# A change to a kernel

A Trainium2 kernel in Tile. Each change is traced through the code before it is run; then its result is given, and at the end why.

## The inputs

From the reference program:

~~~python
D_MODEL = 1024
BATCH = 1
SEQ = 256
DEPTH = 2
CHUNK = 64
N_META = 16
SSM_WIDTH = D_MODEL // 2
SSM_GROUP = 16
N_SSM_GROUPS = SSM_WIDTH // SSM_GROUP
SSM_STATE = 64
HEAD_DIM = 64
ATTN_HEADS = (D_MODEL // 2) // HEAD_DIM
ATTN_WIDTH = ATTN_HEADS * HEAD_DIM
Q_BLOCK = 128
D_FF = 2816
N_BRANCH = 2
RMS_EPS = 1e-6
DT_MIN, DT_MAX = 1e-3, 1e-1
IN_WIDTH = SSM_WIDTH + 3 * ATTN_WIDTH + ATTN_HEADS + N_BRANCH * D_MODEL
kernel_name = "hybrid_s5_fox_macaron_meta"
~~~

The reference program's inputs, by name, type and shape:

~~~text
x: float32 [1, 256, 1024]
meta: float32 [16, 1024]
g_ffn1: float32 [2, 1024]
w1_gate: float32 [2, 1024, 2816]
w1_up: float32 [2, 1024, 2816]
w1_down: float32 [2, 2816, 1024]
g_mix: float32 [2, 1024]
w_in: float32 [2, 1024, 4104]
b_gate: float32 [2, 2048]
b_f: float32 [2, 8]
ssm_a_re: float32 [2, 32, 64]
ssm_a_im: float32 [2, 32, 64]
ssm_log_dt: float32 [2, 32]
ssm_b_re: float32 [2, 32, 64, 16]
ssm_b_im: float32 [2, 32, 64, 16]
ssm_c_re: float32 [2, 32, 16, 64]
ssm_c_im: float32 [2, 32, 16, 64]
ssm_d: float32 [2, 512]
w_glu: float32 [2, 512, 1024]
w_br_a: float32 [2, 512, 1024]
w_br_b: float32 [2, 512, 1024]
w_o: float32 [2, 1024, 1024]
g_ffn2: float32 [2, 1024]
w2_gate: float32 [2, 1024, 2816]
w2_up: float32 [2, 1024, 2816]
w2_down: float32 [2, 2816, 1024]
g_final: float32 [1024]
~~~

## The kernel

This version passes the check below. Parts that the changes do not touch are left out, as marked.

~~~python
import numpy as np
import concourse.bacc as bacc
import concourse.bass as bass
import concourse.tile as tile
from concourse import bass_utils, mybir
F32 = mybir.dt.float32
F32R = mybir.dt.float32r
I32 = mybir.dt.int32
AF = mybir.ActivationFunctionType
ALU = mybir.AluOpType
AX = mybir.AxisListType
PSUM = bass.MemoryType.PSUM
P = 128
D = 1024
KD = D // P
SEQ = 256
NMETA = 16
T = SEQ + NMETA
DFF = 2816
NF = DFF // P
DEPTH = 2
HEADS = 8
HD = 64
NJ = 16
TS = T // 2
EPS = 1e-6
LEAD = 4
RAW = 5
SMALL = 200
FFN_BUDGET = 800.0
QKV_BUDGET = 1400.0
GATE_BUDGET = 3000.0
LATE_BUDGET = 2200.0
EARLY_B = 0
LATE_GATES = 8
MID = 4
BLOCK = 1024
MASKED = -float(2.0 ** 100)
O_U, O_Q, O_K, O_V, O_F, O_G = 0, 512, 1024, 1536, 2048, 2056
MAGIC = 12582912.0
TOKB = ((0, NMETA), (NMETA, P), (NMETA + P, P))
PCOL = {}
def _pcols():
    n = 0
    for name, w in (("g1", KD), ("gm", KD), ("g2", KD), ("bg", 16), ("bf", 1), ("d", 4)):
        for l in range(DEPTH):
            PCOL[name, l] = n
            n += w
    PCOL["gf", 0] = n
    n += KD
    for name in ("are", "aim", "ldt"):
        PCOL[name, 0] = n
        n += DEPTH * NJ
    return n
NPAR = _pcols()
C_ID, C_LO, C_HI, C_MASK, C_SELP, C_SELM = 0, 128, 129, 0, 128, 136
NCONST, NCONSTR = 130, 144
def layer_units():
    ffn = [KD * P] * (2 * NF) + [8 * P, 8 * P, 6 * P] * KD
    mix = [KD * P] * 33 + [KD * P] * (4 + 4 + 4 + 8)
    return ffn + mix + ffn
def plan():
    units = layer_units() * DEPTH
    blocks, where, off = [], [], 0
    for i, w in enumerate(units):
        if i > 4 and blocks and blocks[-1][1] + w <= BLOCK:
            blocks[-1][1] += w
        else:
            blocks.append([off, w])
        where.append((len(blocks) - 1, blocks[-1][1] - w, w))
        off += w
    return blocks, where, off
BLOCKS, WHERE, NCOL = plan()
class Slots:
    def __init__(self, pool, tag, n, shape):
        self.pool, self.tag, self.shape = pool, tag, shape
        self.free, self.held, self.count = list(range(n)), {}, 0
    def take(self, dt=F32):
        i = self.free.pop(0)
        self.count += 1
        t = self.pool.tile(self.shape, dt, tag=f"{self.tag}{i}", name=f"{self.tag}{i}_{self.count}", bufs=1)
        self.held[id(t)] = (i, t)
        return t
    def give(self, *tiles):
        for t in tiles:
            self.free.append(self.held.pop(id(t))[0])
class Tiles:
    def __init__(self, slots, n, dt=F32):
        self.slots = slots
        self.t = [slots.take(dt) for _ in range((n + 3) // 4)]
    def __call__(self, i, n=1):
        t = self.t[i // 4]
        return t[:, i % 4] if n == 1 else t[:, i % 4 : i % 4 + n]
    def give(self):
        self.slots.give(*self.t)
class Weights:
    def __init__(self, nc, pool, dram):
        self.nc, self.pool, self.dram = nc, pool, dram
        self.raw, self.part = {}, {}
        self.nb = self.nh = self.nl = self.nu = 0
    def load(self):
        if self.nb >= len(BLOCKS):
            return
        off, w = BLOCKS[self.nb]
        t = self.pool.tile([P, BLOCK], F32, tag="raw", name=f"raw{self.nb}", bufs=RAW)
        src = self.dram[off * P : (off + w) * P].rearrange("(p n) -> p n", p=P)
        self.nc.sync.dma_start(t[:, :w], src)
        self.raw[self.nb] = t
        self.nb += 1
    def high(self):
        i, nc = self.nh, self.nc
        if i >= len(WHERE):
            return
        b, c, w = WHERE[i]
        while self.nb <= min(b + RAW - 1, len(BLOCKS) - 1):
            self.load()
        r = self.raw[b][:, c : c + w]
        hi = self.pool.tile([P, D], F32R, tag="wh", name=f"wh{i}", bufs=LEAD + 1)
        nc.scalar.copy(hi[:, :w], r)
        self.part[i] = (hi, r)
        self.nh += 1
    def low(self):
        i, nc = self.nl, self.nc
        if i >= len(WHERE):
            return
        w = WHERE[i][2]
        hi, r = self.part[i]
        lo = self.pool.tile([P, D], F32R, tag="wl", name=f"wl{i}", bufs=LEAD)
        nc.vector.tensor_sub(lo[:, :w], r, hi[:, :w].bitcast(F32))
        self.part[i] = (hi, lo)
        self.nl += 1
    def take(self):
        hi, lo = self.part.pop(self.nu)
        self.nu += 1
        return hi, lo
def body(tc, nc, ins, out):
    v, s, pe = nc.vector, nc.scalar, nc.tensor
    with (
        tc.tile_pool(name="const", bufs=1) as cp,
        tc.tile_pool(name="w", bufs=1) as wp,
        tc.tile_pool(name="m4", bufs=1) as mp,
        tc.tile_pool(name="tmp", bufs=1) as tp,
        tc.tile_pool(name="ps", bufs=1, space=PSUM) as pp,
        tc.tile_pool(name="b2", bufs=1, space=PSUM) as bp,
        tc.manual_schedule(),
    ):
        names = iter(range(10**6))
        halves = Slots(mp, "m", 17, [P, 4, T])
        banks = Slots(pp, "ps", 6, [P, 512])
        temps = Slots(tp, "t", 6, [P, T])
        bank, tmp = banks.take, temps.take
        def big(n, dt=F32):
            return Tiles(halves, n, dt)
        def buf(tag, bufs, shape, dt=F32):
            return tp.tile(shape, dt, tag=tag, name=f"{tag}{next(names)}", bufs=bufs)
        W = Weights(nc, wp, ins["wts"])
        h = cp.tile([P, KD, T], F32, name="h")
        par = cp.tile([P, NPAR], F32, name="par")
        con = cp.tile([P, NCONST], F32, name="con")
        nc.scalar.dma_start(par, ins["par"])
        W.load()
        for d in range(0, KD, 2):
            nc.sync.dma_start(h[:, d : d + 2], ins["hT"][:, d : d + 2])
        nc.gpsimd.dma_start(con, ins["con"])
        ident = con[:, C_ID : C_ID + P]
        ones = cp.tile([P, P], F32, name="ones")
        v.memset(ones, 1.0)
        eps = cp.tile([P, 1], F32, name="eps")
        v.memset(eps, EPS)
        acc = cp.tile([P, T], F32, name="acc")
        rstd = cp.tile([P, T], F32, name="rstd")
        def pc(name, l, i=0, n=1):
            c = PCOL[name, l] + i
            return par[:, c : c + n]
        state = {"tick": 0, "bg": None, "credit": 0.0, "budget": FFN_BUDGET}
        queue, tails, mids = [], [], []
        tail = tails.append
        def later(n, fn):
            queue.append((state["tick"] + n, fn))
        def due(limit):
            while True:
                for i, (t, fn) in enumerate(queue):
                    if t <= limit:
                        queue.pop(i)
                        fn()
                        break
                else:
                    return
        def background(all_of_it=False):
            g = state["bg"]
            state["credit"] = min(state["credit"], 0.0) + state["budget"]
            while g is not None and (all_of_it or state["credit"] > 0):
                c = next(g, None)
                if c is None:
                    state["bg"] = g = None
                elif c < 0:
                    return
                else:
                    state["credit"] -= c
        def tick():
            state["tick"] += 1
            W.high()
            due(state["tick"])
            W.low()
            background()
            while tails:
                tails.pop(0)()
        def flush():
            due(10**9)
            while tails:
                tails.pop(0)()
        def finish_background():
            while state["bg"] is not None or mids:
                background(True)
                for fn in [mids.pop(0) for _ in range(len(mids))]:
                    fn()
                due(state["tick"] + 1)
        def unit(ps, hi, lo, c0, ks, xh, xl, k0, t0, first=True, last=True, l0=0):
            n = T - t0
            ks = range(ks) if isinstance(ks, int) else ks
            for i in ks:
                if len(mids) and i == MID:
                    for fn in [mids.pop(0) for _ in range(len(mids))]:
                        fn()
                a, b = hi[:, c0 + i * P : c0 + (i + 1) * P], lo[:, c0 + i * P : c0 + (i + 1) * P]
                mh, ml = xh(k0 + i)[:, t0:], xl(l0 + k0 + i)[:, t0:]
                pe.matmul(ps[:, :n], lhsT=a, rhs=mh, start=first and i == ks[0], stop=False)
                pe.matmul(ps[:, :n], lhsT=a, rhs=ml, start=False, stop=False)
                pe.matmul(ps[:, :n], lhsT=b, rhs=mh, start=False, stop=last and i == ks[-1])
        def group(specs, early, kts, xh, xl, t0, l0=0):
            for ps, hi, lo, c0 in specs:
                unit(ps, hi, lo, c0, early, xh, xl, 0, t0, True, False, l0)
            for ps, hi, lo, c0 in specs:
                unit(ps, hi, lo, c0, range(early, kts), xh, xl, 0, t0, False, True, l0)
        def split(hi, lo, x, then=None, when=None):
            s.copy(hi, x)
            def low():
                v.tensor_sub(lo, x, hi.bitcast(F32))
                if then is not None:
                    then()
            if when is None:
                later(1, low)
            else:
                when(low)
        def norm_in(d, gname, l, hh, hl, t0):
            x, g = h[:, d, t0:], pc(gname, l, d)
            a, b = hh(d)[:, t0:], hl(d)[:, t0:]
            s.activation(a, x, AF.Copy, scale=g)
            def low():
                v.scalar_tensor_tensor(b, x, g, a.bitcast(F32), ALU.mult, ALU.subtract)
            later(1, low)
        def square(d, t0):
            q = acc if d == 0 else tmp()
            s.activation(q[:, t0:], h[:, d, t0:], AF.Square)
            def add():
                v.tensor_add(acc[:, t0:], acc[:, t0:], q[:, t0:])
                temps.give(q)
            if d:
                later(1, add)
        def norm_scale(t0):
            ps = bank()
            pe.matmul(ps[:, : T - t0], lhsT=ones, rhs=acc[:, t0:], start=True, stop=True)
            r = tmp()
            s.activation(r[:, t0:], ps[:, : T - t0], AF.Sqrt, bias=eps, scale=1.0 / D)
            v.reciprocal(rstd[:, t0:], r[:, t0:])
            temps.give(r)
            banks.give(ps)
        def ffn(hh, hl, t0, finish, opening=None):
            n = T - t0
            ah, al = big(NF, F32R), big(NF, F32R)
            for f in range(NF):
                pg, pu = bank(), bank()
                if f == 0:
                    group([(pg, *W.take(), 0), (pu, *W.take(), 0)], KD - 1, KD, hh, hl, t0)
                    if opening is None:
                        norm_scale(t0)
                    else:
                        opening()
                    tick()
                else:
                    unit(pg, *W.take(), 0, KD, hh, hl, 0, t0)
                    tick()
                    unit(pu, *W.take(), 0, KD, hh, hl, 0, t0)
                if f == 1 and opening is not None:
                    norm_scale(t0)
                def e1(pg=pg, pu=pu, f=f):
                    x, y = tmp(), tmp()
                    v.tensor_mul(x[:, :n], pg[:, :n], rstd[:, t0:])
                    s.activation(y[:, :n], x[:, :n], AF.Silu)
                    temps.give(x)
                    banks.give(pg)
                    def e2():
                        v.tensor_mul(y[:, :n], y[:, :n], pu[:, :n])
                        banks.give(pu)
                        s.copy(ah(f)[:, t0:], y[:, :n])
                        def e3():
                            v.tensor_sub(al(f)[:, t0:], y[:, :n], ah(f)[:, t0:].bitcast(F32))
                            temps.give(y)
                        later(1, e3)
                    later(1, e2)
                later(3 if f == 0 and opening is not None else 1, e1)
                tick()
            hh.give()
            hl.give()
            for d in range(KD):
                ps = bank()
                if d == 0:
                    flush()
                for c, kts in enumerate((8, 8, 6)):
                    unit(ps, *W.take(), 0, kts, ah, al, 8 * c, t0, c == 0, c == 2)
                    tick()
                def e(ps=ps, d=d):
                    t = tmp()
                    v.tensor_mul(t[:, t0:], ps[:, :n], rstd[:, t0:])
                    banks.give(ps)
                    v.scalar_tensor_tensor(h[:, d, t0:], t[:, t0:], 0.5, h[:, d, t0:], ALU.mult, ALU.add)
                    temps.give(t)
                    finish(d)
                later(1, e)
            ah.give()
            al.give()
            flush()
        N2 = DEPTH * NJ
        ssm = {n: cp.tile([P, N2], F32, name=f"ssm_{n}") for n in ("mag", "er", "ei", "kr", "ki")}
        def small(name):
            return tp.tile([P, N2], F32, tag=f"s_{name}", name=f"s_{name}{next(names)}", bufs=1)
        def exp_small(dst, x, a, n, r):
            v.tensor_scalar(a, x, 88.0, -87.0, ALU.min, ALU.max)
            yield SMALL
            v.tensor_scalar(n, a, 1.4426950408889634, MAGIC, ALU.mult, ALU.add)
            yield SMALL
            v.tensor_scalar(n, n, MAGIC, None, ALU.subtract)
# ... lines 333 to 342 left out
            i = tp.tile([P, N2], I32, tag="s_i", name=f"s_i{next(names)}", bufs=1)
# ... lines 344 to 347 left out
        def ssm_setup():
# ... lines 349 to 391 left out
            yield SMALL
            v.scalar_tensor_tensor(sn, mag, -1.0, sn, ALU.add, ALU.add)
            yield SMALL
            v.tensor_mul(dt, mag, ei)
# ... lines 396 to 401 left out
            yield SMALL
            v.reciprocal(a, a)
            yield SMALL
            v.tensor_mul(kr, sn, are)
# ... lines 406 to 412 left out
            v.tensor_mul(ki, dt, are)
            yield SMALL
            v.tensor_mul(n, sn, aim)
            yield SMALL
            v.tensor_sub(ki, ki, n)
            yield SMALL
            v.tensor_mul(ki, ki, a)
            yield SMALL
        E = cp.tile([P, 2, NJ, TS + 1], F32, name="E")
        Bm = cp.tile([P, 2, 4, P], F32, name="Bm")
        Cx = cp.tile([P, 4, NJ, 32], F32, name="Cx")
        Dg = cp.tile([P, 4, P], F32, name="Dg")
        def ssm_tables(l):
            js = slice(l * NJ, (l + 1) * NJ)
            nc.gpsimd.dma_start(Bm, ins["B"][l])
            cslot = halves.take()
            Cm = cslot.rearrange("p a t -> p (a t)")[:, : 2 * NJ * 32].rearrange("p (r j c) -> p r j c", r=2, j=NJ)
            nc.gpsimd.dma_start(Cm, ins["C"][l])
            pr, pi, a, b = (small(x)[:, :NJ] for x in ("a", "n", "r", "dt"))
            v.tensor_copy(pr, ssm["er"][:, js])
            v.tensor_copy(pi, ssm["ei"][:, js])
            v.memset(E[:, 0, :, 0:1], 1.0)
            v.memset(E[:, 1, :, 0:1], 0.0)
            n = 1
            flat = buf("vn", 1, [P, 3 * 512])
            def square_power():
                v.tensor_mul(a, pr, pi)
# ... lines 440 to 453 left out
                yield SMALL
                v.tensor_scalar(a, a, -0.5, 1.5, ALU.mult, ALU.add)
                yield SMALL
                v.tensor_mul(pr, pr, a)
# ... lines 458 to 488 left out
            ki = ssm["ki"][:, js].unsqueeze(2).to_broadcast([P, NJ, 32])
            v.tensor_mul(Cx[:, 0], Cm[:, 0], kr)
            yield 600
            v.tensor_mul(u, Cm[:, 1], ki)
            yield 600
            v.tensor_sub(Cx[:, 0], Cx[:, 0], u)
            yield 600
            v.tensor_scalar(Cx[:, 1], Cx[:, 0], -1.0, None, ALU.mult)
            yield 300
            v.tensor_mul(Cx[:, 2], Cm[:, 0], ki)
            yield 600
            v.tensor_mul(u, Cm[:, 1], kr)
            yield 600
            v.scalar_tensor_tensor(Cx[:, 2], Cx[:, 2], -1.0, u, ALU.mult, ALU.subtract)
            yield 600
            v.tensor_scalar(Cx[:, 3], Cx[:, 2], -1.0, None, ALU.mult)
            yield 600
            halves.give(cslot)
            for m in range(4):
                v.tensor_scalar(Dg[:, m], ident, pc("d", l, m), None, ALU.mult)
                yield 100
        def ssm_branch(l, uv, ya, t0, ready):
            n = T - t0
            def bu(j):
                pb = bp.tile([P, 2, 512], F32, tag="b2", name=f"bu{next(names)}")
                m, q = divmod(j, 4)
                for r in range(2):
                    pe.matmul(
                        pb[:, r, :T], lhsT=Bm[32 * q : 32 * q + 32, r, m, :],
                        rhs=uv(m)[32 * q : 32 * q + 32, :], start=True, stop=True,
                    )
                return pb
            def out_m(m, qt):
                ps = bank()
                pe.matmul(ps[:, :n], lhsT=Dg[:, m], rhs=uv(m)[:, t0:], start=True, stop=False)
                for x, row, a, b, stop in (
                    (0, 3, t0, TS, False), (3, 2, t0, TS, False), (1, 3, TS, T, False), (2, 2, TS, T, False),
                    (0, 0, t0, T, False), (2, 1, t0, T, True),
                ):
                    for q in range(4):
                        pe.matmul(
                            ps[32 * q : 32 * q + 32, a - t0 : b - t0], lhsT=Cx[:, x, 4 * m + q, :],
                            rhs=qt[q][:, row, a:b], start=False, stop=stop,
                        )
                return ps
            def turn(dst, x, j):
                d = dst.rearrange("p (k r) t -> p k r t", k=2)
                for a, tab in ((0, E[:, :, j, 1:][:, :, ::-1]), (TS, E[:, :, j, :TS])):
                    v.tensor_tensor(
                        d[:, :, :, a : a + TS], x[:, :, a : a + TS].unsqueeze(1).to_broadcast([P, 2, 2, TS]),
                        tab.unsqueeze(2).to_broadcast([P, 2, 2, TS]), ALU.mult,
                    )
                    yield 635
            pbs = {}
            def ask(j):
                mids.append(lambda: pbs.__setitem__(j, bu(j)))
            while 0 not in ready:
                yield -1
            ask(0)
            for j in range(NJ):
                m, q = divmod(j, 4)
                p = buf("p", 1, [P, 4, T])
                g = buf("g", 1, [P, 2, T])
                while j not in pbs:
                    yield -1
                yield from turn(p, pbs.pop(j)[:, :, :T], j)
                if j + 1 < NJ:
                    assert (j + 1) // 4 in ready
                    ask(j + 1)
                c, d = (x.rearrange("p r (s t) -> p (r s) t", s=2) for x in (p[:, :2], p[:, 2:]))
# ... lines 559 to 563 left out
                for r in range(2):
                    v.tensor_tensor_scan(g[:, r], mg, p[:, r], 0.0, ALU.mult, ALU.add)
                    yield 352
                if q == 0:
                    qt = []
                while not halves.free:
                    yield -1
                qt.append(halves.take())
                yield from turn(qt[q], g, j)
                if q == 3:
                    def finish(m=m, qt=qt):
                        if not banks.free:
                            mids.append(finish)
                            return
                        ps = out_m(m, qt)
                        halves.give(*qt)
                        def store():
                            s.copy(uv(m)[:, t0:], ps[:, :n])
                            banks.give(ps)
                            stored.append(m)
                        later(1, store)
                    mids.append(finish)
        stored = []
        selp = cp.tile([P, 8], F32R, name="selp")
        selm = cp.tile([P, 8], F32R, name="selm")
        identr = cp.tile([P, P], F32R, name="identr")
        maskr = cp.tile([P, P], F32R, name="maskr")
        def mixer(l, hh, hl, t0, finish):
            n = T - t0
            blocks = [b for b in range(3) if TOKB[b][0] >= t0]
            uv, qs, ks = big(4), big(4), big(4)
            vn = buf("vn", 1, [P, 3 * 512]).rearrange("p (b c) -> p b c", b=3)
            cum = buf("cum", 1, [P, T], F32R)
            def scaled(ps, dst, lo):
                v.tensor_mul(dst[:, lo:], ps[:, : T - lo], rstd[:, lo:])
                banks.give(ps)
            ready = set()
            def have_u(ps, m):
                scaled(ps, uv(m), 0)
                ready.add(m)
            ya = big(8, F32R)
            state["bg"] = ssm_branch(l, uv, ya, t0, ready)
            state["budget"] = QKV_BUDGET
            for m in range(4):
                if m == 0:
                    first = [bank(), bank()]
                    group([(p, *W.take(), 0) for p in first], KD - 1, KD, hh, hl, 0)
                    norm_scale(0)
                ps = first[m] if m < 2 else bank()
                if m >= 2:
                    unit(ps, *W.take(), 0, KD, hh, hl, 0, 0)
                tick()
                later(1 if m else 2, lambda ps=ps, m=m: have_u(ps, m))
            psf = bank()
            unit(psf, *W.take(), 0, KD, hh, hl, 0, 0)
            tick()
            rT = buf("rT", 2, [P, 4])
            nbf = buf("nbf", 2, [P, 1])
            def forget1():
                y, e, w, c = tmp(), tmp(), tmp(), tmp()
                v.tensor_scalar(nbf, pc("bf", l), -1.0, None, ALU.mult)
                v.tensor_mul(y, psf[:, :T], rstd)
                banks.give(psf)
                s.activation(e, y, AF.Abs, bias=pc("bf", l))
                s.activation(e, e, AF.Exp, scale=-1.0)
                s.activation(y, y, AF.Relu, bias=nbf, scale=-1.0)
                s.activation(w, e, AF.Identity, bias=ones[:, 0:1])
                s.activation(c, w, AF.Ln)
                def forget2():
                    v.scalar_tensor_tensor(w, w, -1.0, e, ALU.add, ALU.subtract)
                    v.scalar_tensor_tensor(y, y, -1.0, c, ALU.mult, ALU.subtract)
                    v.tensor_add(y, y, w)
                    v.tensor_tensor_scan(c, ones[:, 0:1].to_broadcast([P, T]), y, 0.0, ALU.mult, ALU.add)
                    def forget3():
                        hi = tmp(F32R)
                        s.copy(hi, c)
                        s.activation(w, hi.bitcast(F32), AF.Copy, scale=con[:, C_HI : C_HI + 1])
                        def forget4():
                            v.scalar_tensor_tensor(cum, c, con[:, C_LO : C_LO + 1], w, ALU.mult, ALU.add)
                            temps.give(y, e, w, c, hi)
                        later(2, forget4)
                    later(2, forget3)
                later(3, forget2)
            later(1, forget1)
            pt = bank()
            for b, (o, w) in enumerate(TOKB):
                pe.transpose(pt[:w, b * P : (b + 1) * P], rstd[:, o : o + w], ident)
            def turned(pt=pt):
                for b, (_, w) in enumerate(TOKB):
                    s.copy(rT[:w, b : b + 1], pt[:w, b * P : b * P + 1])
                banks.give(pt)
            later(1, turned)
            for m in range(4):
                ps = bank()
                unit(ps, *W.take(), 0, KD, hh, hl, 0, 0)
                tick()
                def e1(ps=ps, m=m):
                    t = buf("vt", 2, [P, T])
                    s.copy(t, ps[:, :T])
                    banks.give(ps)
                    def e2():
                        pt = bank()
                        for b, (o, w) in enumerate(TOKB):
                            pe.transpose(pt[:w, b * P : (b + 1) * P], t[:, o : o + w], ident)
                        def e3():
                            for b, (o, w) in enumerate(TOKB):
                                s.activation(
                                    vn[:w, b, m * P : (m + 1) * P], pt[:w, b * P : (b + 1) * P], AF.Copy,
                                    scale=rT[:w, b : b + 1],
                                )
                            banks.give(pt)
                        later(1, e3)
                    later(1, e2)
                later(1, e1)
            for m in range(8):
                ps = bank()
                lo = 0 if m < 4 else t0
                unit(ps, *W.take(), 0, KD, hh, hl, 0, lo)
                tick()
                dst = ks(m) if m < 4 else qs(m - 4)
                later(1, lambda ps=ps, dst=dst, lo=lo: scaled(ps, dst, lo))
            heads = {}
            def scores(hd):
                m, r0 = divmod(hd, 2)
                rows = slice(r0 * HD, r0 * HD + HD)
                ps = bank()
                pt = buf("P", 3, [P, 2 * T - P + NMETA])
                cols = {0: (2 * T - P, NMETA), 1: (T, NMETA + P), 2: (0, T)}
                for b in blocks:
# ... lines 693 to 715 left out
                    def soft2():
                        rc = buf("rc", 2, [P, 4])
                        v.reciprocal(rc[:, some], rs[:, some])
                        for b in blocks:
                            c, nk = cols[b]
                            s.activation(pt[:, c : c + nk], pt[:, c : c + nk], AF.Copy, scale=rc[:, b : b + 1])
# ... lines 722 to 724 left out
            def flip(hd):
# ... lines 726 to 732 left out
                pe.transpose(pb[:, P : 2 * P], pt[:, NMETA : NMETA + P], ident)
                pe.transpose(pb[:, 2 * P : 3 * P], pt[:, NMETA + P : T], ident)
                def e():
                    fa = buf("fa", 2, [P, T])
                    fb = buf("fb", 2, [P, 3 * P])
                    s.copy(fa[:NMETA, t0:], pa[:NMETA, t0:T])
                    s.copy(fb, pb[:, : 3 * P])
                    banks.give(pa, pb)
                    heads[hd] = (fa, fb)
                later(1, e)
            def values(m):
                ps = bank()
                pair = []
                for r0 in range(2):
                    hd = 2 * m + r0
                    pair.append((slice(r0 * HD, r0 * HD + HD), slice(hd * HD, hd * HD + HD), *heads.pop(hd)))
                if t0 == 0:
                    for rows, cc, fa, fb in pair:
                        pe.matmul(ps[rows, :NMETA], lhsT=vn[:NMETA, 0, cc], rhs=fa[:NMETA, :NMETA], start=True, stop=True)
                for rows, cc, fa, fb in pair:
                    pe.matmul(ps[rows, NMETA:T], lhsT=vn[:NMETA, 0, cc], rhs=fa[:NMETA, NMETA:], start=True, stop=False)
                for rows, cc, fa, fb in pair:
                    pe.matmul(ps[rows, NMETA + P : T], lhsT=vn[:, 2, cc], rhs=fb[:, 2 * P :], start=False, stop=False)
                for rows, cc, fa, fb in pair:
                    pe.matmul(ps[rows, NMETA:T], lhsT=vn[:, 1, cc], rhs=fb[:, : 2 * P], start=False, stop=True)
                def e():
                    split(yb(m)[:, t0:], yb(4 + m)[:, t0:], ps[:, t0:T], lambda: banks.give(ps), tail)
                later(1, e)
            def gelus():
                for m in stored:
                    y = uv(m)[:, t0:]
                    s.activation(y, y, AF.Gelu_apprx_tanh)
                    split(ya(m)[:, t0:], ya(4 + m)[:, t0:], y)
                stored.clear()
            yb = big(8, F32R)
            gB, gA = big(8), None
            for i in range(16):
                state["budget"] = GATE_BUDGET if i < 11 else LATE_BUDGET
                if i == 8:
                    qs.give()
                    ks.give()
                    gA = big(8)
                g, m = (gB, i) if i < 8 else (gA, i - 8)
                ps = bank()
                unit(ps, *W.take(), 0, KD, hh, hl, 0, t0)
                tick()
                def e(ps=ps, dst=g(m)[:, t0:], late=i >= 16 - LATE_GATES):
                    if late:
                        s.copy(dst, ps[:, :n])
                    else:
                        v.tensor_mul(dst, ps[:, :n], rstd[:, t0:])
                    banks.give(ps)
                later(1, e)
                if 5 <= i < 12 and i % 2 == 1:
                    values((i - 5) // 2)
                if 3 <= i < 11:
# ... lines 789 to 792 left out
            hl.give()
            flush()
            gate_todo = [(gB, 8, m) for m in range(8)] + [(gA, 0, m) for m in range(8)]
            def gates(k):
                for g, o, m in gate_todo[:k]:
                    if o == 0 and m >= 8 - LATE_GATES:
                        v.tensor_mul(g(m)[:, t0:], g(m)[:, t0:], rstd[:, t0:])
                    s.activation(g(m)[:, t0:], g(m)[:, t0:], AF.Sigmoid, bias=pc("bg", l, o + m))
                del gate_todo[:k]
            def branch_b(i):
                hi, lo = W.take()
                for k in range(2):
                    ps = bank()
                    unit(ps, hi, lo, k * 512, 4, yb, yb, 0, t0, l0=4)
                    def e(ps=ps, d=2 * i + k):
                        v.tensor_mul(gB(d)[:, t0:], ps[:, :n], gB(d)[:, t0:])
                        banks.give(ps)
                    later(2, e)
                gates(1)
                tick()
            gelus()
            for i in range(EARLY_B):
                branch_b(i)
            finish_background()
            state["budget"] = FFN_BUDGET
            flush()
            gelus()
            flush()
            uv.give()
            zg = big(8, F32R)
            for m in range(4):
                if m == 0:
                    specs = []
                    for _ in range(2):
                        hi, lo = W.take()
                        specs += [(bank(), hi, lo, 0), (bank(), hi, lo, 512)]
                    group(specs, 3, 4, ya, ya, t0, 4)
                elif m > 1:
                    hi, lo = W.take()
                    specs = [(bank(), hi, lo, 0), (bank(), hi, lo, 512)]
                    for x in specs:
                        unit(*x, 4, ya, ya, 0, t0, l0=4)
                p2, p1 = (x[0] for x in specs[2 * (m == 1) :][:2])
                def e(p1=p1, p2=p2, m=m):
                    t = tmp()
                    s.activation(t[:, :n], p2[:, :n], AF.Sigmoid)
                    def e2():
                        v.tensor_mul(t[:, :n], t[:, :n], p1[:, :n])
                        banks.give(p1, p2)
                        split(zg(m)[:, t0:], zg(4 + m)[:, t0:], t[:, :n], lambda: temps.give(t))
                    later(1, e2)
                tick()
                later(1, e)
                gates(3)
            flush()
            ya.give()
            mh, ml = big(8, F32R), big(8, F32R)
            for i in range(4):
                if i + EARLY_B < 4:
# ... lines 852 to 859 left out
                for k in range(2):
                    def e(ps=specs[k][0], d=2 * i + k):
                        t = tmp()
                        v.tensor_mul(t[:, :n], ps[:, :n], gA(d)[:, t0:])
                        banks.give(ps)
                        v.tensor_add(t[:, :n], t[:, :n], gB(d)[:, t0:])
                        split(mh(d)[:, t0:], ml(d)[:, t0:], t[:, :n], lambda: temps.give(t))
                    later(2, e)
                gates(1)
                tick()
            flush()
            yb.give()
            zg.give()
            gA.give()
            gB.give()
            first = [bank(), bank()]
            group([(p, *W.take(), 0) for p in first], 6, KD, mh, ml, t0)
            for d in range(8):
                ps = first[d] if d < 2 else bank()
                if d >= 2:
                    unit(ps, *W.take(), 0, KD, mh, ml, 0, t0)
                def e(ps=ps, d=d):
                    v.tensor_add(h[:, d, t0:], ps[:, :n], h[:, d, t0:])
                    banks.give(ps)
                    finish(d)
                tick()
                later(1, e)
            mh.give()
            ml.give()
            flush()
        hh, hl = big(KD, F32R), big(KD, F32R)
        W.high()
        for d in range(KD):
            norm_in(d, "g1", 0, hh, hl, 0)
            state["tick"] += 1
            due(state["tick"])
            if d == 0:
                W.low()
            if d in (1, 4, 6):
                W.high()
            if d in (3, 6):
                W.low()
        flush()
        s.copy(identr, ident)
        conr = tmp()
        nc.gpsimd.dma_start(conr[:, :NCONSTR], ins["conr"])
        s.copy(maskr, conr[:, C_MASK : C_MASK + P])
        s.copy(selp, conr[:, C_SELP : C_SELP + 8])
        s.copy(selm, conr[:, C_SELM : C_SELM + 8])
        temps.give(conr)
        def setup_then_tables():
            yield from ssm_setup()
            yield from ssm_tables(0)
        def squares():
            for d in range(KD):
                square(d, 0)
                state["tick"] += 1
                due(state["tick"])
        state["bg"] = setup_then_tables()
        for l in range(DEPTH):
            last = l == DEPTH - 1
            t0 = NMETA if last else 0
            nh = []
            def fin(gname, ll, lo):
                def f(d):
                    if not nh:
                        nh.extend((big(KD, F32R), big(KD, F32R)))
                    norm_in(d, gname, ll, nh[0], nh[1], lo)
                    square(d, lo)
                return f
            ffn(hh, hl, 0, fin("gm", l, 0), squares if l == 0 else None)
            finish_background()
            hh, hl = nh
            nh = []
            mixer(l, hh, hl, t0, fin("g2", l, t0))
            hh, hl = nh
            nh = []
            if not last:
                state["bg"] = ssm_tables(l + 1)
                ffn(hh, hl, t0, fin("g1", l + 1, 0))
                hh, hl = nh
            else:
                ffn(hh, hl, t0, lambda d: square(d, t0))
        norm_scale(NMETA)
        for d in range(KD):
            o = tmp()
            temps.give(o)
            v.scalar_tensor_tensor(o[:, NMETA:], h[:, d, NMETA:], pc("gf", 0, d), rstd[:, NMETA:], ALU.mult, ALU.mult)
            nc.sync.dma_start(out[d * P : (d + 1) * P, :], o[:, NMETA:])
def _tiles(w):
    k, c = w.shape
    return w.reshape(k // P, P, c // P, P).transpose(2, 1, 0, 3)
def _stream(inp):
    out = np.empty(NCOL * P, np.float32)
    units = []
    def put(a):
        units.append(np.ascontiguousarray(a).reshape(P, -1))
    def ffn(wg, wu, wd):
        g, u, d = _tiles(wg), _tiles(wu), _tiles(wd)
        for f in range(NF):
            put(g[f])
            put(u[f])
        for i in range(KD):
            for a, b in ((0, 8), (8, 16), (16, 22)):
                put(d[i][:, a:b])
    def pair(w, c):
        t = _tiles(w)
        for a, b in c:
            put(np.concatenate([t[a], t[b]], axis=1))
    for l in range(DEPTH):
# ... lines 970 to 973 left out
        put(_tiles(np.tile(w[:, O_F : O_F + HEADS], (1, P // HEADS)))[0])
# ... lines 975 to 996 left out
def _params(inp):
    par = np.zeros((P, NPAR), np.float32)
    def put(name, l, a):
        par[:, PCOL[name, l] : PCOL[name, l] + a.shape[1]] = a
    for l in range(DEPTH):
        for name, key in (("g1", "g_ffn1"), ("gm", "g_mix"), ("g2", "g_ffn2"), ("bg", "b_gate"), ("d", "ssm_d")):
            put(name, l, inp[key][l].reshape(-1, P).T)
        put("bf", l, np.tile(inp["b_f"][l], P // HEADS)[:, None])
# ... lines 1005 to 1009 left out
def _consts():
    c, r = np.zeros((P, NCONST), np.float32), np.zeros((P, NCONSTR), np.float32)
    c[:, C_ID : C_ID + P] = np.eye(P)
    r[:, C_MASK : C_MASK + P] = np.where(np.arange(P)[None, :] <= np.arange(P)[:, None], 0.0, MASKED)
    for hd in range(HEADS):
        r[[hd, HEADS + hd], C_SELP + hd] = 8.0
        r[[hd, HEADS + hd], C_SELM + hd] = -8.0
    c[HEADS : 2 * HEADS, C_LO] = 1.0
    c[:HEADS, C_HI] = 1.0
    c[HEADS : 2 * HEADS, C_HI] = -1.0
    return c, r
def _ssm_mats(inp):
    B = np.zeros((DEPTH, P, 2, 4, P), np.float32)
    C = np.zeros((DEPTH, P, 2, NJ, 32), np.float32)
    for r, (kb, kc) in enumerate((("ssm_b_re", "ssm_c_re"), ("ssm_b_im", "ssm_c_im"))):
        for gi in range(2):
            b = inp[kb].reshape(DEPTH, 4, 4, 2, 64, 16)[:, :, :, gi]
            for q in range(4):
                rows = slice(q * 32 + gi * 16, q * 32 + gi * 16 + 16)
                B[:, rows, r, :, gi * 64 : gi * 64 + 64] = b[:, :, q].transpose(0, 3, 1, 2)
            c = inp[kc].reshape(DEPTH, NJ, 2, 16, 64)[:, :, gi]
            C[:, gi * 64 : gi * 64 + 64, r, :, gi * 16 : gi * 16 + 16] = c.transpose(0, 3, 1, 2)
    return B, C
def kernel(**inputs):
    inp = {k: np.asarray(a) for k, a in inputs.items()}
    B, C = _ssm_mats(inp)
# ... lines 1036 to 1046 left out
    ins = {
        k: nc.dram_tensor(k, a.shape, mybir.dt.from_np(a.dtype), kind="ExternalInput").ap()
        for k, a in arrays.items()
    }
    out = nc.dram_tensor("out", (D, SEQ), F32, kind="ExternalOutput").ap()
# ... lines 1052 to 1059 left out
~~~

## The check

Each version is built for the chip and then run in the instruction-level simulator with its race detector on. The run must end, and the outputs must be finite and agree with the reference within bounds. A version can fail by a data race, a semaphore race, a deadlock, NaN or inf, wrong values, a read of memory that it has not written, or a refusal by the build. The simulator fills memory that was never written with NaN and refuses most reads of bytes that still belong to an earlier tile. Tile gives a tile its slot at its first write; tiles of one tag take their slots in the order in which the code first writes them, while other ready work may be reordered; a deadlock over slots is found when the kernel is built.

## Change 1, to the kernel above

~~~diff
--- before.py
+++ after.py
@@ -199,9 +199,12 @@
                     state["credit"] -= c
         def tick():
             state["tick"] += 1
-            W.high()
+            pump = not state.pop("pumped", False)
+            if pump:
+                W.high()
             due(state["tick"])
-            W.low()
+            if pump:
+                W.low()
             background()
             while tails:
                 tails.pop(0)()
@@ -228,8 +231,12 @@
                 pe.matmul(ps[:, :n], lhsT=a, rhs=ml, start=False, stop=False)
                 pe.matmul(ps[:, :n], lhsT=b, rhs=mh, start=False, stop=last and i == ks[-1])
         def group(specs, early, kts, xh, xl, t0, l0=0):
-            for ps, hi, lo, c0 in specs:
+            for i, (ps, hi, lo, c0) in enumerate(specs):
                 unit(ps, hi, lo, c0, early, xh, xl, 0, t0, True, False, l0)
+                if i == 0:
+                    W.high()
+                    W.low()
+                    state["pumped"] = True
             for ps, hi, lo, c0 in specs:
                 unit(ps, hi, lo, c0, range(early, kts), xh, xl, 0, t0, False, True, l0)
         def split(hi, lo, x, then=None, when=None):
@@ -260,11 +267,13 @@
         def norm_scale(t0):
             ps = bank()
             pe.matmul(ps[:, : T - t0], lhsT=ones, rhs=acc[:, t0:], start=True, stop=True)
-            r = tmp()
-            s.activation(r[:, t0:], ps[:, : T - t0], AF.Sqrt, bias=eps, scale=1.0 / D)
-            v.reciprocal(rstd[:, t0:], r[:, t0:])
-            temps.give(r)
-            banks.give(ps)
+            def root():
+                r = tmp()
+                s.activation(r[:, t0:], ps[:, : T - t0], AF.Sqrt, bias=eps, scale=1.0 / D)
+                v.reciprocal(rstd[:, t0:], r[:, t0:])
+                temps.give(r)
+                banks.give(ps)
+            later(1, root)
         def ffn(hh, hl, t0, finish, opening=None):
             n = T - t0
             ah, al = big(NF, F32R), big(NF, F32R)
@@ -941,6 +950,7 @@
             else:
                 ffn(hh, hl, t0, lambda d: square(d, t0))
         norm_scale(NMETA)
+        flush()
         for d in range(KD):
             o = tmp()
             temps.give(o)
~~~

### Trace

1. The diff in order.
- `tick()`: `W.high()` and `W.low()` are skipped once when `state["pumped"]` is set. This touches tags "wh" (5 slots), "wl" (4) and "raw" (5).
- `group()`: after the first spec's early matmuls it issues `W.high()`, `W.low()` and sets the flag.
- `norm_scale()`: the matmul stays in place. The Sqrt, the reciprocal into `rstd`, and both gives move into `root`, queued by `later(1, root)`. This touches one "ps" bank, one "t" slot and `rstd`.
- End of `body`: a `flush()` after `norm_scale(NMETA)`.

2. Pump, slots of "wh" and "wl". The prelude issues `W.high()` once before the loop and at d = 1, 4, 6, so 4 highs; `W.low()` runs at d = 0, 3, 6, so 3 lows. The first `group` takes units 0 and 1, both split already. After unit 0's early part the pump issues wh4 in the fifth free slot and wl3 in the fourth free slot. The next `tick` skips both, so the count per tick is unchanged. The tick after that issues wh5 over wh0 and wl4 over wl0, by which time both units' matmuls stand earlier in the code. No waiting cycle arises here.

3. Pump, later groups. Each tick adds one high and one low, so the lead of 4 and 3 returns before every group that follows as many ticks as takes. The mixer's first group takes 2 and ticks at m = 0 and m = 1. The `zg` group takes 2 units (four specs) and ticks at m = 0 and m = 1. The final projection takes 2 and ticks at d = 0 and d = 1. In all of them one pump replaces one tick's pair, and the flag is popped by the first tick. Nothing is popped from `W.part` before it is made.

4. Pump and "raw". `high` may load block b+4 into the slot of block b-1 while one low of b-1 is still to come. The load sits on the sync queue and waits for that low; the low is a vector subtract of data and a wh tile already produced. It does not need the new load, so the wait ends.

5. `root` in an ordinary FFN (`opening is None`). At f = 0 with counter K: `norm_scale(t0)` queues root at K+1, then `tick()` makes K+1 and `due` runs root. Only after that does `later(1, e1)` queue e1 for K+2. So `rstd` is written before e1 reads it.

6. `root` in the mixer. After `group`, `norm_scale(0)` queues root for K+1. The `tick()` of m = 0 runs it, and `later(1 if m else 2, ...)` then queues `have_u` after it. The transpose of `rstd` into `pt` comes several ticks on. The order holds there too.

7. `root` with an opening, i.e. layer 0's first FFN, called with `squares`. Is root still ahead of the first reader of `rstd`? Let the counter be A-1 after `opening()`.
- f = 0: `tick()` gives A. The branch `if f == 1 and opening is not None` is not taken, so no norm yet. `later(3 if f == 0 and opening is not None else 1, e1)` queues e1(f=0) at A+3. The closing `tick()` gives A+1.
- f = 1: `unit(pg...)`, `tick()` gives A+2; `due(A+2)` leaves e1(0) in place. `unit(pu...)`. Then `norm_scale(t0)` issues the ones-matmul and queues root at A+3. `later(1, e1)` queues e1(1) at A+3. The closing `tick()` gives A+3.
- `due(A+3)` scans `for i, (t, fn) in enumerate(queue)` from the front and pops the first entry with `t <= limit`. The list is [e1(0), root, e1(1)], all at A+3. e1(0) was appended first and is popped first.

8. What e1(0) does: `v.tensor_mul(x[:, :n], pg[:, :n], rstd[:, t0:])`, t0 = 0, n = 272. It reads all of `rstd`. Who has written `rstd` by then? The tile is made by `cp.tile` with no memset. The only printed writer is `v.reciprocal(rstd[:, t0:], ...)` inside root, whose first use is the very next queue entry. Before the change the reciprocal was issued directly by `norm_scale` at f = 1, ahead of the closing tick, so the delay of 3 was just enough; now it is one list position late.

9. Could something reorder or rescue this? The context opens `tc.manual_schedule()`, and dependencies are formed from access history in the order traced. The multiply is traced before the reciprocal on the same vector engine, so the reciprocal becomes a later writer that must follow this reader. The background generator `ssm_setup` is partly left out; its printed lines and operands name its own `ssm` and small tiles, with no sign of `rstd`. The read therefore meets bytes no instruction has written.

10. Other places, briefly. Temps at that tick: e1(0) takes x and y and returns x, root takes r and returns it, and e1(1) takes its own pair: below 6. Banks: pg and pu of f = 0 and f = 1 plus the norm bank make 5 of 6. At the end, `flush()` runs root before the `rstd[:, NMETA:]` reads, which closes that use.

11. Weighing. The pump keeps its counts, and three kinds of norm call keep their order. The opening FFN does not: e1(0) and root fall due at the same tick and list order puts the reader first, on every schedule. NaN would follow from the filled memory, but the read of never-written `rstd` comes before any spread to an output. The forecast is failure by a read of unwritten memory at the first FFN's first gate multiply.

Verdict before the run: it reads memory that it has not written, or goes out of bounds (chance of passing: 3 in 100).

### Result

The version read memory that it had not written, or went out of bounds.

~~~text
RuntimeError: Attempt to read data for sbuf tensor rstd_91 (id: 13) accessed memory that's uninitialized
~~~

## Trying a fix

Steps 7 to 9 found this fault: the uninitialized tensor rstd_91 is `rstd`, read by e1(0), which precedes root in the queue when both fall due at A+3. The reader needs a later tick; delaying it keeps the deferred root intact.

~~~diff
--- before.py
+++ after.py
@@ -308,5 +308,5 @@
                         later(1, e3)
                     later(1, e2)
-                later(3 if f == 0 and opening is not None else 1, e1)
+                later(4 if f == 0 and opening is not None else 1, e1)
                 tick()
             hh.give()
~~~

At A+3 root now runs first and e1(1) second; e1(0) follows at A+4. The two banks of f = 0 stay held one tick longer, but after f = 2 takes its pair only 5 of 6 are out. At A+5 at most three y tiles and one x are held, 4 of 6. The other norms already order root before readers. A fault hidden behind the first read remains the main risk. Chance of passing: 91 in 100.

The patched version passed the check.

The run confirms the later tick: e1(0) now follows root, so the patch cures the fault and keeps both the pump and the deferred root; it was not run on a chip. It gives up one tick of the first gate's evacuation, holding its two banks that much longer. The forecast's three y tiles are a loose bound; recounted, two and one x. Running root directly in the opening case is another place, untested.

## Why change 1 failed

The rule comes from the code: `due` issues entries of equal tick in the order in which they were appended, so where `tick` issues both (a `flush()` goes by the order of appending alone) a deferred reader must either fall due at a later tick than its deferred writer, or share its tick and be appended after it, as e1(1) is. Before the change, `norm_scale` issued the reciprocal directly, ahead of the closing tick of f = 1, and this protected the delay of 3. On a chip (not run) the multiply would read whatever SBUF held, giving wrong activations for f = 0.

The trace in hindsight. The forecast was right, and by the real cause. Step 7 decided it, with step 8 supplying the absence of any earlier writer. The four highs and three lows of the prelude and the five of six banks hold on a recount.

The result settles step 9's question whether something would reorder or rescue the read: nothing did. The pass of the patched version, which keeps the pump and the deferred root, bears out steps 2 to 6 on slots and order, and step 10 on the banks and the final `flush()`; step 10's count of temps is of the unpatched order, which did not run to its end. Step 9 leaned on left-out lines of `ssm_setup` and said so; step 3 spoke of every later group without saying that lines 852 to 859, where `group` may be called again, are left out.

To carry over. When a writer is moved into a deferred queue, recount the due tick of every reader that was delayed to suit the old, immediate writer, and settle equal ticks by the order in which the entries were appended.
